# A two-block transformer forward pass with attention heads and a 32-expert MoE

A Trainium2 kernel in Tile, and a series of changes to it. Each change is traced through the code, then its result is given.

The kernel runs two transformer blocks over 512 tokens; products of weights split into `hi` and `lo` float32r halves accumulate in eight PSUM banks tagged `acc`, `s`, `pv` and `t`. In `attention` and `chunk_attention`, `head` returns score steps, which fill the `e{i}` tiles, and the `pv` steps that transpose and multiply them; `interleave` merges one head's scores with the `pv` steps of the head before, and `Filler` weaves projection work between them. `tc.manual_schedule` fixes the PE order there, while Tile orders the other engines by tile dependencies and by free slots. The MoE gathers rows per expert by indirect DMA, and the generator `run` does gate, up and down projections, paused at yields so that neighbouring experts overlap. All experts but the last two scatter-add into `y2` in DRAM; the last two are added by matmuls with `pick`.

## The inputs

The reference program's inputs, by name, type and shape:

~~~text
x: float32 [1, 512, 1024]
c: float32 [1, 1024]
w_mod: float32 [2, 1024, 6144]
b_mod: float32 [2, 6144]
g_attn: float32 [2, 1024]
w_in: float32 [2, 1024, 3078]
diff_lambda: float32 [2, 4, 32]
subln_g: float32 [2, 64]
forget_bias: float32 [2, 6]
w_out: float32 [2, 1024, 1024]
g_mlp: float32 [2, 1024]
w_up: float32 [2, 1024, 5632]
conv_w: float32 [2, 3, 2816]
conv_b: float32 [2, 2816]
w_down: float32 [2, 2816, 1024]
g_final: float32 [1024]
mem_2: float32 [1, 256, 1024]
ln1_w_2: float32 [1, 1024]
w_in_2: float32 [1, 1024, 2560]
conv_w_2: float32 [1, 4, 512]
conv_b_2: float32 [1, 512]
rnn_wa_2: float32 [1, 8, 64, 64]
rnn_ba_2: float32 [1, 512]
rnn_wx_2: float32 [1, 8, 64, 64]
rnn_bx_2: float32 [1, 512]
rnn_lambda_2: float32 [1, 512]
rel_bias_2: float32 [1, 8, 257]
gn_rnn_w_2: float32 [1, 512]
gn_att_w_2: float32 [1, 512]
w_out_2: float32 [1, 1024, 1024]
ln2_w_2: float32 [1, 1024]
mem_norm_w_2: float32 [1024]
xq_w_2: float32 [1, 1024, 1024]
xk_w_2: float32 [1, 1024, 1024]
xv_w_2: float32 [1, 1024, 1024]
xo_w_2: float32 [1, 1024, 1024]
ln3_w_2: float32 [1, 1024]
router_group_w_2: float32 [1, 1024, 4]
router_group_b_2: float32 [1, 4]
router_expert_w_2: float32 [1, 4, 1024, 8]
router_expert_b_2: float32 [1, 4, 8]
expert_gate_w_2: float32 [1, 32, 1024, 512]
expert_up_w_2: float32 [1, 32, 1024, 512]
expert_down_w_2: float32 [1, 32, 512, 1024]
final_norm_w_2: float32 [1024]
~~~

## The kernel

This version passes the check below. Parts that the changes do not touch are left out, as marked.

~~~python
import math
from contextlib import ExitStack, contextmanager, nullcontext
import numpy as np
import concourse.bass as bass
import concourse.tile as tile
from concourse import mybir
F32 = mybir.dt.float32
F32R = mybir.dt.float32r
I32 = mybir.dt.int32
AF = mybir.ActivationFunctionType
ALU = mybir.AluOpType
PSUM = bass.MemoryType.PSUM
P = 128
T = 512
D = 1024
KD = D // P
NT = T // P
DFF = 2816
KF = DFF // P
HF = KF // 2
BIG = 1e30
WCH = 4 * 262
def ap_of(t, dims, off=0):
    return bass.AP(tensor=t.tensor, offset=t.offset + off, ap=[list(t.ap[0])] + [list(d) for d in dims])
def bcast(a, n):
    return bass.AP(tensor=a.tensor, offset=a.offset, ap=[[0, P], [1, n]])
AHEAD = 200
FU = 4
SHARE = [1.3] * 4 + [1.0] * 9 + [0.4]
LEAD = 6
MODS = [0] * 4 + [1] * 2 + [2] * 11
XA = [0, 2, 2, 2, 2, 0, 0, 0]
MA = [1] * 8 + [2] * 4
HALF = [slice(0, T // 2), slice(T // 2, T)]
def interleave(*lists):
    at = [((j + 0.5) / len(l) + 0.2 * (n > 0), n, f) for n, l in enumerate(lists) for j, f in enumerate(l)]
    return [f for _, _, f in sorted(at, key=lambda t: t[:2])]
class Filler:
    def __init__(self, pieces, total):
        self.pieces, self.total, self.n, self.marks = pieces, total, 0, set()
    def step(self):
        m = next(self.pieces, None)
        if m is None:
            return False
        self.n += 1
        if m is not True:
            self.marks.add(m)
        return True
    def upto(self, mark):
        while mark not in self.marks and self.step():
            pass
    def weave(self, bites, goal):
        n0, goal = self.n, goal * self.total
        for j, b in enumerate(bites):
            b()
            while self.n < n0 + (goal - n0) * (j + 1) / len(bites) and self.step():
                pass
    def rest(self):
        while self.step():
            pass
BANKS = dict(acc=2, s=2, pv=1, t=3)
class Norm:
    def __init__(self, B, nk, dim, scale=None, n=T, pool=None):
        self.B, self.nk, self.dim, self.scale, self.n, self.r = B, nk, dim, scale, n, None
        self.acc = (pool or B.tmp).tile([P, T], F32, tag="sqa", name="sqa", bufs=1)
        self.last = (pool or B.tmp).tile([P, T], F32, tag="sql", name="sql", bufs=1)
# ... lines 67 to 73 left out
    def sums(self, s):
        B = self.B
# ... lines 76 to 82 left out
    def early(self):
        self.r = [self.rstd(hf) for hf in range(2)]
    def rstd(self, hf=None):
        if hf is not None and self.r:
            return self.r[hf]
        s = slice(0, self.n) if hf is None else HALF[hf]
        return self.B.rsqrt(self.sums(s), self.dim, (s.stop - s.start) // P)
class Block:
    def __init__(self, tc, I, ctx):
        self.tc, self.nc, self.I = tc, tc.nc, I
        nc = self.nc
        self.const = ctx.enter_context(tc.tile_pool(name="const", bufs=1))
        self.vec = ctx.enter_context(tc.tile_pool(name="vec", bufs=2))
        self.ps = ctx.enter_context(tc.tile_pool(name="ps", bufs=1, space=PSUM))
# ... lines 97 to 104 left out
        self.identr = self.const.tile([P, P], F32R, name="identr")
        nc.vector.tensor_copy(self.identr, self.ident)
        self.ones = self.const.tile([P, P], F32, name="ones")
        nc.vector.memset(self.ones, 1.0)
        self.epsn = self.const.tile([P, 1], F32, name="epsn")
        nc.vector.memset(self.epsn, 1e-6)
        self.x = [self.xp.tile([P, T], F32, name=f"x{k}") for k in range(KD)]
    def pool(self, name, **kw):
        return self.tc.tile_pool(name=name, bufs=1, reuse_waits="tile", **kw)
    @contextmanager
    def extra(self):
        with self.pool("wx", side="right") as self.wx:
            yield
    def vload(self, name, shape):
        t = self.vec.tile(shape, F32, name="v_" + name, tag="v_" + name, bufs=1)
        self.nc.sync.dma_start(out=t, in_=self.I[name])
        return t
    def cload(self, name, shape, pool=None):
        t = (pool or self.const).tile(shape, F32, name="c_" + name)
        self.nc.sync.dma_start(out=t, in_=self.I[name])
        return t
    def wchunk(self, src, n, x=False):
        nc = self.nc
        raw = self.wp.tile([P, WCH], F32, tag="wr", name="wr", bufs=3)[:, :n]
        pool, nb = (self.wx, 3) if x else (self.wp, 3)
        hi = pool.tile([P, WCH], F32R, tag="wh", name="wh", bufs=nb)[:, :n]
        lo = pool.tile([P, WCH], F32R, tag="wl", name="wl", bufs=nb)[:, :n]
# ... lines 132 to 135 left out
    def split(self, src, hi, lo, hi_eng=None):
        nc = self.nc
        if hi_eng is nc.vector:
            nc.vector.tensor_copy(hi, src)
        else:
            nc.scalar.copy(hi, src)
        return nc.vector.tensor_sub(lo, src, hi)
    def mm3(self, ps, wh, wl, ah, al, first, last):
        mm = self.nc.tensor.matmul
        mm(ps, wh, ah, start=first, stop=False)
        mm(ps, wh, al, start=False, stop=False)
        mm(ps, wl, ah, start=False, stop=last)
    def acc_set(self, wide):
        self.turn, self.acc_tags = -1, ["acc", "acc", "s", "s", "pv", "t"] if wide else ["acc"]
    def bank(self, tag, name):
        return self.ps.tile([P, T], F32, tag=tag, name=name, bufs=BANKS[tag])
    def acc(self, name="acc"):
        self.turn += 1
        return self.bank(self.acc_tags[self.turn % len(self.acc_tags)], name)
    def pst(self, name="pt"):
        return self.bank("t", name)
    def wtile(self, src, kt_n, m=P, x=False):
        out = []
        for k0 in range(0, kt_n, 8):
# ... lines 160 to 163 left out
    def fm(self, ps, w, act, s=slice(0, T), ks=None):
        for k in range(len(w)) if ks is None else ks:
            ah, al = act[k]
            self.mm3(ps, *w[k], ah[:, s], al[:, s], k == 0, k == len(w) - 1)
    def linear_fm(self, src, act, kt_n, n=T):
        ps = self.acc()
        self.fm(ps[:, :n], self.wtile(src, kt_n), act, slice(0, n))
        return ps
    def fm_group(self, ws, act_of):
# ... lines 173 to 178 left out
        return pss
    def residual(self, srcs, act, kt_n, gate, norms, tail=0, pre=lambda: None, after=None, begun=()):
        nc = self.nc
        def done(n, ps, s):
# ... lines 183 to 206 left out
    def linear_tm(self, src, act, ntt=NT, n=256, ws=None, act_of=None):
# ... lines 208 to 210 left out
        for t0 in range(0, ntt, 2):
# ... lines 212 to 225 left out
            yield from pss
    def wtm(self, src, n=256, x=False):
        return [self.wchunk(src[kp], 4 * n, x) for kp in range(KD // 4)]
    def tt(self, name, n=T):
        return self.tmp.tile([P, T], F32, tag="t", name=name, bufs=5)[:, :n]
    def lnexp(self):
        self.nc.scalar.preload_act_table_set("natural_log_exp_and_others")
    def rsqrt(self, sums, dim, w, eps=None):
        nc = self.nc
        epst, epsv = (self.epsn, 1e-6) if eps is None else eps
        t = self.vec.tile([P, 4, w], F32, name="rs", tag=f"rs{w}", bufs=4)
# ... lines 237 to 244 left out
    def spread(self, r, name="R"):
        R = self.pst(name)
        for j in range(r.shape[1]):
            self.nc.tensor.transpose(R[:, j * P:(j + 1) * P], r[:, j:j + 1].to_broadcast([P, P]), self.ident)
        return R[:, :r.shape[1] * P]
    def hslot(self, k, n=T):
        return (self.hp.tile([P, T], F32R, tag=f"hh{k}", name="hh")[:, :n],
                self.hp.tile([P, T], F32R, tag=f"hl{k}", name="hl")[:, :n])
# ... lines 253 to 265 left out
    def gsplit(self, src, g, slot):
        nc = self.nc
        nc.scalar.activation(slot[0], src, AF.Identity, scale=g)
        nc.vector.scalar_tensor_tensor(slot[1], src, g, slot[0], op0=ALU.mult, op1=ALU.subtract)
    def spread_to(self, r, t):
        self.nc.scalar.copy(t, self.spread(r))
        return t
    def normed(self, norm, gain, shift=None, keep=None, ahead=AHEAD):
        slots = [self.hslot(k) for k in range(KD)]
        def act_of(hf):
            with self.tc.high_priority(offset=ahead):
                R = self.spread(norm.rstd(hf))
                for k in range(KD):
                    self.apply(k, self.x[k], HALF[hf], R, gain, shift, slots[k], keep)
            return slots
        return slots, act_of
    def mod_begin(self, layer):
        nc = self.nc
        mod = self.vec.tile([P, 48], F32, name="mod", tag="mod", bufs=2)
        bm = self.vec.tile([P, 48], F32, name="bm", tag="bm", bufs=2)
        nc.sync.dma_start(out=bm, in_=self.I["b_mod"][layer])
        return mod, bm
    def mod_part(self, layer, mod, bm, cols, pool=None):
        nc = self.nc
        for j in cols:
            if pool is None:
                w = self.wp.tile([P, WCH], F32, tag="wr", name="wm", bufs=3)[:, :D]
            else:
                w = pool.tile([P, D], F32, tag="wm", name="wm", bufs=4)
# ... lines 295 to 297 left out
    def score(self, i, pairs, bias, st, m=0):
        nc = self.nc
        n = (i + 1) * P
        ps = self.bank("s", "s")[:, :n]
        q = slice(i * P, (i + 1) * P)
        for a, (qs, ks) in enumerate(pairs):
            nc.tensor.matmul(ps, qs[:, q], ks[:, :n], start=a == 0, stop=a == len(pairs) - 1)
        e = self.at.tile([P, n], F32, tag=f"e{i}", name="e", bufs=2)
        lo, den = st[:, m, 0, i:i + 1], st[:, m, 1, i:i + 1]
# ... lines 307 to 310 left out
    def head(self, pairs, bias_of, v_of, out, lam=None, after=None, down=True):
        nc = self.nc
        st = self.at.tile([P, 2, 2, NT], F32, tag="st", name="st", bufs=4)
        p, two = {}, []
        def s(i, m):
            e = self.score(i, pairs[m], bias_of(i), st, m)
            two.append(e)
            if m < len(pairs) - 1:
                return
            nc.vector.reciprocal(st[:, :len(pairs), 1, i], st[:, :len(pairs), 1, i])
            p[i] = two[0]
            if lam is not None:
                nc.vector.tensor_mul(st[:, 1, 1, i:i + 1], st[:, 1, 1, i:i + 1], lam)
                nc.scalar.mul(e, e, st[:, 1, 1, i:i + 1])
                nc.vector.scalar_tensor_tensor(p[i], p[i], st[:, 0, 1, i:i + 1], e, op0=ALU.mult, op1=ALU.subtract)
            else:
                if i == NT - 1:
                    nc.scalar.mul(e, e, st[:, 0, 1, i:i + 1])
                else:
                    nc.vector.tensor_scalar(e, e, st[:, 0, 1, i:i + 1], None, op0=ALU.mult)
            two.clear()
        steps = [lambda i=i, m=m: s(i, m) for i in (reversed(range(NT)) if down else range(NT)) for m in range(len(pairs))]
        return steps, self.pv(p, v_of, out, after)
    def pv(self, p, v_of, out, after):
        nc = self.nc
        groups = [(0,), (1, 3), (2,)]
        at, hl, po = {}, {}, []
        def turn(g):
            pt, c = self.pst(), 0
            for j in g:
                at[j] = c
                for i in range(j, NT):
                    nc.tensor.transpose(pt[:, c:c + P], p[i][:, j * P:(j + 1) * P], self.ident)
                    c += P
            ph = self.at.tile([P, T], F32R, tag="ph", name="ph", bufs=2)[:, :c]
            pl = self.at.tile([P, T], F32R, tag="pl", name="pl", bufs=2)[:, :c]
            self.split(pt[:, :c], ph, pl)
            hl[g] = (ph, pl)
        def product(g):
            if not po:
                po.append(self.bank("pv", "pv"))
            for h in hl[g]:
                for j in g:
                    n = (NT - j) * P
                    nc.tensor.matmul(po[0][:, j * P:], v_of(j), h[:, at[j]:at[j] + n], start=j == 0 and h is hl[g][0],
                                     stop=h is hl[g][1] and j == groups[-1][-1])
        def end():
            product(groups[2])
            t = self.tt("ot")[:64]
            nc.scalar.copy(t, po[0][64:128, :])
            nc.vector.tensor_add(out, po[0][0:64, :], t)
            if after is not None:
                after()
        def mid(a):
            turn(groups[a])
            product(groups[a - 1])
        return [lambda: turn(groups[0]), lambda: mid(1), lambda: mid(2), end]
    def tm_pieces(self, groups, ntt=NT):
# ... lines 369 to 371 left out
        for gi, (src, n, act, each, end, more) in enumerate(groups):
            ws = ws if ws is not None else self.wtm(src, n)
            nws = None
            for tt in range(ntt):
                s = slice(tt * P, (tt + 1) * P)
                ps = self.acc()[:, :n]
                for k in range(KD):
                    wh, wl = ws[k // 4]
# ... lines 380 to 403 left out
    def operands(self, qk, kind, qscale, out, mark, second=None):
# ... lines 405 to 407 left out
        op = lambda: self.at.tile([P, T], F32R, tag="op", name="op", bufs=self.nop)
        S = []
        def turned(a):
            pt = self.pst()
            for tt in range(NT):
                nc.tensor.transpose(pt[:, tt * P:(tt + 1) * P], qk[tt][:, a * P:(a + 1) * P], self.ident)
            return pt
# ... lines 415 to 440 left out
    def rope(self, ps, d, cs):
# ... lines 442 to 444 left out
        t1 = self.at.tile([P, 256], F32, tag="qk", name="qk", bufs=6)
        t2 = self.at.tile([P, 256], F32, tag="rp", name="rp2", bufs=2)
# ... lines 447 to 454 left out
    def qk_copy(self, ps, r=None):
        t = self.at.tile([P, 256], F32, tag="qk", name="qk", bufs=6)
        if r is None:
            self.nc.scalar.copy(t, ps[:, :256])
        else:
            self.nc.vector.tensor_scalar(t, ps[:, :256], r, None, op0=ALU.mult)
        return t
# ... lines 462 to 469 left out
def first_block(B, debug=None):
    with B.pool("const1") as c1:
        return first_block_(B, c1, debug)
def memory_kv(B, pool, load_x, mods, early, nxt):
    nc, I = B.nc, B.I
    kd, vd = B.kd, B.vd
    gm = pool.tile([P, KD], F32, name="gm")
    nc.sync.dma_start(out=gm, in_=I["mem_g"])
    mt = [pool.tile([P, 256], F32, name=f"m{k}") for k in range(KD)]
# ... lines 479 to 483 left out
    for k in range(KD):
        mn.append((pool.tile([P, 256], F32R, name=f"mh{k}"), pool.tile([P, 256], F32R, name=f"ml{k}")))
        B.gsplit(mt[k], gm[:, k:k + 1], mn[k])
    r = pool.tile([P, 2], F32, name="rm")
    nc.vector.tensor_copy(r, nm.rstd())
    R = B.spread_to(r, pool.tile([P, 256], F32, name="Rm"))
    def buf():
        return pool.tile([P, 256], F32, tag="kv", name="kv", bufs=4)
# ... lines 492 to 508 left out
def first_block_(B, const, debug):
    tc, nc, I = B.tc, B.nc, B.I
    B.scb = const.tile([P, D], F32, name="scb")
    B.epss = const.tile([P, 1], F32, name="epss")
    nc.vector.memset(B.epss, 1e-5)
    mods, gains = {}, {}
    def begin(layer):
        mod, bm = mods[layer] = B.mod_begin(layer)
        g1 = B.vec.tile([P, KD], F32, name="g1", tag="g1")
        g2 = B.vec.tile([P, KD], F32, name="g2", tag="g2")
# ... lines 519 to 521 left out
    def gain(layer, a):
        gs = B.vec.tile([P, KD], F32, name="gs", tag="gs")
        j = 8 + 24 * a
        nc.vector.scalar_tensor_tensor(gs, mods[layer][0][:, j:j + 8], 1.0, gains[layer][a], op0=ALU.add, op1=ALU.mult)
        return gs
# ... lines 527 to 536 left out
    def some(n):
        B.mod_part(0, *mods[0], left[:n], pool)
        del left[:n]
    def load_x(n):
        for k in xs[:n]:
            nc.sync.dma_start(out=B.x[k], in_=I["xT"][k])
            nm.add(k, B.x[k], slice(0, T))
        del xs[:n]
# ... lines 545 to 557 left out
    for layer in range(2):
        lam_init = 0.8 - 0.6 * math.exp(-0.3 * layer)
        mod, bm = mods[layer]
        cw = B.vec.tile([P, KF, 4], F32, name="cw", tag="cw")
        nc.sync.dma_start(out=cw, in_=I["conv"][layer])
        sg = B.vec.tile([P, 1], F32, name="sg", tag="sg")
        nc.sync.dma_start(out=sg, in_=I["subln"][layer])
        fb = B.vec.tile([P, 6], F32, name="fb", tag="fb")
        nc.sync.dma_start(out=fb, in_=bcast(I["fbias"][layer:layer + 1], 6))
        lp = B.vec.tile([P, 4, 32], F32, name="lp", tag="lp")
        nc.sync.dma_start(out=lp.rearrange("p a b -> p (a b)"), in_=bcast(I["lam"][layer], 128))
        lt = B.vec.tile([P, 64], F32, name="lt", tag="lt")
        lv = B.vec.tile([P, 4], F32, name="lv", tag="lv")
# ... lines 571 to 584 left out
        def late(n):
            B.mod_part(layer, mod, bm, todo[:n])
            del todo[:n]
        with B.pool("op") as op:
            o = [op.tile([P, T], F32, name=f"o{k}") for k in range(KD)]
# ... lines 590 to 607 left out
        if layer == 1:
            c2 = wb.enter_context(B.pool("c2", side="right"))
            gf = B.vec.tile([P, KD], F32, name="gf", tag="gf", bufs=1)
            nc.sync.dma_start(out=gf, in_=I["g_final"])
            if debug is None:
                gg = B.vec.tile([P, KD], F32, name="gg", tag="gg", bufs=1)
# ... lines 614 to 616 left out
        with B.pool("mlp") as mp:
            z = {}
            for f in range(KF):
# ... lines 620 to 623 left out
                y = mp.tile([P, T], F32, tag="y", name="y", bufs=2)
# ... lines 625 to 633 left out
                zh = mp.tile([P, T], F32R, tag=f"zh{f % HF}", name="zh")
                zl = mp.tile([P, T], F32R, tag=f"zl{f % HF}", name="zl")
# ... lines 636 to 672 left out
def attention(B, layer, h, first, o, lam, sg, fb, late, w_out):
    tc, nc, I, at = B.tc, B.nc, B.I, B.at
    w = I["w_qkv"][layer]
    B.acc_set(False)
    strip_of = lambda i: B.strip[:, T - (i + 1) * P:]
    bbias_of = lambda i: B.bbias[:, T - (i + 1) * P:]
    V, qk, QK, st = {}, {}, {}, {}
    fz = at.tile([P, NT, 6], F32, tag="fz", name="fz", bufs=1)
    def decayed(f, S, M2, S2):
        nc.gpsimd.tensor_copy(S2[:64], S[:64])
        nc.gpsimd.tensor_copy(S2[64:66], B.ones[64:66, :1].to_broadcast([2, T]))
        nc.scalar.copy(M2[64:66], st["f"][f // 4][32 * (f % 4):32 * (f % 4) + 2])
        return S2[:66], M2[:66]
    def unit(u):
        qk[u], QK[u] = [], []
        def each(tt, ps):
            if u < 5:
# ... lines 690 to 695 left out
        def end():
            return B.operands(qk[u], "A" if u < 2 else "B", -(32 ** -0.5) if u < 2 else -0.125, QK[u], f"q{u}",
                              (lambda j, *a: decayed(2 * u - 10 + j, *a)) if u >= 5 else None)
        src = I["w_c0"][layer] if u == FU else w[u - (u > FU)]
        return src, 262 if u == FU else 256, h, each, end, (lambda: forget_rows(B, fz, st)) if u == FU else list
    def values(c):
        def each(tt, ps):
            if tt == 0:
                V[c] = [at.tile([P, 4, 2, 64], F32R, tag=f"v{j}", name="v", bufs=2) for j in range(NT)]
            B.v_split([ps], V[c][tt:])
        return w[7 + c], 256, h, each, lambda: [lambda: f"v{c}"], list
    def head(hd):
        u, s = hd // 2, hd % 2
        v = lambda j: V[hd // 4][j][:, hd % 4]
        out = o[u][s * 64:(s + 1) * 64]
        if u < 2:
            return B.head(QK[u][2 * s:2 * s + 2], strip_of, v, out, lam, down=False)
        return B.head([QK[u][s]], bbias_of if u < 5 else strip_of, v, out, down=hd > 4)
    oh, begun = [], []
    def ends():
        def ready(k):
            oh.append(B.hslot(k))
            B.split(o[k], *oh[k])
        for k in range(6):
            ready(k)
        yield True
        for n in range(3):
            begun.append((B.acc() if n < 2 else B.bank("s", "s"), B.wtile(w_out[n], KD)))
            for k in range(6):
                B.fm(*begun[n], oh, ks=[k])
                yield True
            if n == 1:
                yield "o6"
                ready(6)
                for a in range(2):
                    B.fm(*begun[a], oh, ks=[6])
                    yield True
        B.fm(*begun[2], oh, ks=[6])
        yield True
    def pieces():
        yield from B.tm_pieces([unit(1), unit(2), values(1), unit(3), unit(4), values(2), unit(5), unit(6),
                                values(3), unit(7)])
        yield from ends()
    for tt, ps in enumerate(first):
        u0 = unit(0) if tt == 0 else u0
# ... lines 741 to 743 left out
    for tt, ps in enumerate(B.linear_tm(v0[0], h)):
        v0[3](tt, ps)
        for f in turns[tt * len(turns) // NT:(tt + 1) * len(turns) // NT]:
            f()
    with tc.manual_schedule(engines={mybir.EngineType.PE}):
        fill = Filler(pieces(), 192)
        left, more = [], []
        for _ in range(LEAD):
            fill.step()
        for g in range(17):
            if g < 16:
                if g % 2 == 0 and g:
                    fill.upto(f"q{g // 2}")
                steps, rest = head(g)
            else:
                steps, rest = [], []
            if g % 4 == 1:
                fill.upto(f"v{g // 4}") if g > 1 else None
# ... lines 762 to 769 left out
def subln(B, o, sg):
# ... lines 771 to 781 left out
    def scale():
        w = st["w"]
        R = B.pst("R")
        for j in range(NT):
            nc.tensor.transpose(R[:, j * P:(j + 1) * P], w[:, j * P:(j + 1) * P], B.ident)
        nc.vector.scalar_tensor_tensor(o, o, sg, R, op0=ALU.mult, op1=ALU.mult)
    return [sums, scale]
def forget_rows(B, fz, st):
    nc, at = B.nc, B.at
    sm = lambda nm, dt=F32: at.tile([P, NT, 6], dt, tag=nm, name=nm, bufs=1)
# ... lines 792 to 803 left out
    def sums():
        ps = B.pst()[:, :NT * 6]
        nc.tensor.matmul(ps, B.ltri, f2(st["lf"]), start=True, stop=False)
        nc.tensor.matmul(ps, B.ones, f2(st["le"]), start=False, stop=True)
        hl.extend((sm("fh", F32R), sm("fl")))
        B.split(ps, f2(hl[0]), f2(hl[1]))
# ... lines 810 to 816 left out
    def rows(g):
# ... lines 818 to 820 left out
        r = at.tile([P, T], F32R, tag=f"fr{g}", name="fr", bufs=1)
# ... lines 822 to 826 left out
def second_block_dense(B, first, h3, debug=None):
# ... lines 828 to 831 left out
    with ExitStack() as xs:
        xa = xs.enter_context(B.pool("xa"))
        kh, vm = [], []
        for k in range(KD):
            t = B.tt("kf", 256)
            nc.sync.dma_start(out=t, in_=B.kd[k])
            kh.append((xa.tile([P, 256], F32R, name=f"kh{k}"), xa.tile([P, 256], F32R, name=f"kl{k}")))
            B.split(t, *kh[k])
        for j in range(2):
            vm.append((xa.tile([P, D], F32R, name=f"vmh{j}"), xa.tile([P, D], F32R, name=f"vml{j}")))
# ... lines 842 to 846 left out
        R = B.spread_to(nm.rstd(), xa.tile([P, T], F32, name="R2"))
        q = []
        for n in range(KD):
# ... lines 850 to 852 left out
            q.append((xa.tile([P, T], F32R, name=f"qh{n}"), xa.tile([P, T], F32R, name=f"ql{n}")))
# ... lines 854 to 856 left out
        for hd in range(4):
            es = []
            st = xa.tile([P, 2, NT], F32, tag="st", name="st", bufs=4)
            for i in range(NT):
# ... lines 861 to 866 left out
                e = xa.tile([P, 256], F32, tag=f"e{i}", name="e", bufs=2)
# ... lines 868 to 870 left out
            r = xa.tile([P, NT], F32, tag="r", name="r", bufs=4)
# ... lines 872 to 875 left out
            for j in range(2):
# ... lines 877 to 879 left out
                ph = xa.tile([P, T], F32R, tag=f"ph{j}", name="ph", bufs=2)
                pl = xa.tile([P, T], F32R, tag=f"pl{j}", name="pl", bufs=2)
# ... lines 882 to 894 left out
def mixer2(B, first):
# ... lines 896 to 900 left out
    r12 = B.vec.tile([P, 2, NT], F32, name="r12", tag="r12", bufs=1)
    r1, r12 = r12[:, 0], r12[:, 1]
    nc.vector.tensor_copy(r1, n1.rstd())
    q = B.vec.tile([P, NT], F32, name="q", tag="q12", bufs=1)
# ... lines 905 to 908 left out
    sp = B.vec.tile([P, 4, 4], F32, name="sp", tag="sp")
# ... lines 910 to 917 left out
    def hl(pool, nm, n=4):
        return [(pool.tile([P, T], F32R, name=f"{nm}h{f}"), pool.tile([P, T], F32R, name=f"{nm}l{f}")) for f in range(n)]
    with B.pool("ym") as ym:
        yr, ya = hl(ym, "yr"), hl(ym, "ya")
        Rr = ym.tile([P, T], F32, name="Rr")
        with B.pool("rn") as rn:
            R1 = B.spread_to(r1, rn.tile([P, T], F32, name="R1"))
            R12 = B.spread_to(r12, rn.tile([P, T], F32, name="R12"))
            wgt = {}
            for f in range(4):
                wg = rn.tile([P, 2, P], F32, name="wg", tag="wg", bufs=2)
                wgt[f] = (rn.tile([P, 2, P], F32R, name=f"wgh{f}"), rn.tile([P, 2, P], F32R, name=f"wgl{f}"))
# ... lines 930 to 934 left out
            rt = lambda nm: rn.tile([P, T], F32, name=nm)
            xcs, rs, us, ts, xg = [], [], [], [], []
            def linear(f):
                t = rn.tile([P, T], F32, tag="xr", name="xr", bufs=2) if f < 4 else rt(f"g{f}")
                nc.vector.tensor_mul(t, B.linear_fm(I["w_in2"][f], h, KD), R12)
                return t
# ... lines 941 to 947 left out
            def gates(f):
                xc, r, i, t = xcs[f], rt(f"r{f}"), rt(f"i{f}"), rt(f"t{f}")
                xh = rn.tile([P, T], F32R, tag="xh", name="xh", bufs=1)
                xl = rn.tile([P, T], F32R, tag="xl", name="xl", bufs=1)
# ... lines 952 to 968 left out
            with tc.issue_after(last.ins):
                B.lnexp()
                for f in range(4):
                    xc, r, i, t = xcs[f], rs[f], us[f], ts[f]
                    l = rn.tile([P, T], F32, tag="l", name="l", bufs=2)
# ... lines 974 to 998 left out
        def part(n, a, y, R):
            ps = B.acc()
            B.fm(ps, B.wtile(I["w_out2"][n][:, a * T:(a + 1) * T], 4), y)
            t = B.tt("yo")
            nc.vector.tensor_mul(t, ps, R)
            nc.vector.tensor_add(B.x[n], B.x[n], t)
# ... lines 1005 to 1007 left out
        Ra = B.spread_to(na.rstd(), ym.tile([P, T], F32, name="Ra"))
# ... lines 1009 to 1015 left out
def chunk_attention(B, at, h, r12, gn, ya, nr, Rr, st):
# ... lines 1017 to 1019 left out
    def unit(u):
        qk[u], QK[u] = [], []
        return (w[u], 256, h, lambda tt, ps: qk[u].append(B.qk_copy(ps, r12[:, tt:tt + 1])),
                lambda: B.operands(qk[u], "B", -0.125, QK[u], f"q{u}"), list)
    def values(c):
        def each(tt, ps):
            if tt == 0:
                V[c] = [at.tile([P, 4, 2, 64], F32R, tag=f"v{j}", name="v", bufs=2) for j in range(NT)]
            B.v_split([ps], V[c][tt:], r12[:, tt:tt + 1])
        return w[4 + c], 256, h, each, lambda: [lambda: f"v{c}"], list
    def head(hd):
        u, s = hd // 2, hd % 2
        if s == 0:
            Y[u] = at.tile([P, T], F32, tag="y", name="y", bufs=2)
        sb = at.tile([P, T], F32, tag="strip", name="strip", bufs=2)
        nc.sync.dma_start(out=sb, in_=I["rel"][hd])
        nc.vector.tensor_scalar(sb, sb, -1.0, None, op0=ALU.mult)
        nc.vector.memset(sb[0:64, T - 64:], BIG)
        def after():
            if u == 0:
                B.spread_to(nr.rstd(), Rr)
                st["na"] = Norm(B, 4, 512)
            st["na"].add(u, Y[u], slice(0, T))
            B.gsplit(Y[u], gn[:, 4 + u:5 + u], ya[u])
        return B.head([QK[u][s]], lambda i: sb[:, T - (i + 1) * P:],
                      lambda j: V[hd // 4][j][:, hd % 4], Y[u][s * 64:(s + 1) * 64], after=after if s else None)
    u0, v0 = unit(0), values(0)
    for tt, ps in enumerate(B.linear_tm(u0[0], h)):
        u0[3](tt, ps)
    turns = u0[4]()
    for tt, ps in enumerate(B.linear_tm(v0[0], h)):
        v0[3](tt, ps)
        for f in turns[tt * len(turns) // NT:(tt + 1) * len(turns) // NT]:
            f()
    with tc.manual_schedule(engines={mybir.EngineType.PE}):
        fill = Filler(B.tm_pieces([unit(1), unit(2), values(1), unit(3)]), 72)
        left = []
        for g in range(9):
            steps, rest = [], []
            if g < 8:
                if g % 2 == 0 and g:
                    fill.upto(f"q{g // 2}")
                steps, rest = head(g)
            if g == 5:
                fill.upto("v1")
            fill.weave(interleave(steps, left), (g + 1) / 6)
            left = rest
        fill.rest()
NE = 32
CAP = 96
LAST = 2
NRAW = 15
NR1 = 13
NH = 3
NG = 2
NOV = 10
OOB = 4096.0
AX = mybir.AxisListType
class Router:
    def __init__(self, B, io, mp):
        nc, I = B.nc, B.I
        self.B = B
        wr = mp.tile([P, KD, 36], F32, name="wrt")
        self.wh = mp.tile([P, KD, 36], F32R, name="wrh")
        self.wl = mp.tile([P, KD, 36], F32R, name="wrl")
        nc.sync.dma_start(out=wr, in_=I["router_w"])
        B.split(wr, self.wh, self.wl)
        self.rb = mp.tile([P, 36], F32, name="rb")
# ... lines 1088 to 1090 left out
        self.tok = mp.tile([P, NT, 1], F32, name="tok")
        nc.sync.dma_start(out=self.tok, in_=I["tok"])
        self.slot = mp.tile([P, 1], F32, name="slot")
        nc.sync.dma_start(out=self.slot, in_=I["slot"])
        self.lt = mp.tile([P, P], F32, name="ltri")
        nc.sync.dma_start(out=self.lt, in_=I["ltri"])
        self.ltr = mp.tile([P, P], F32R, name="ltr")
        nc.vector.tensor_copy(self.ltr, self.lt)
        self.onesr = mp.tile([P, P], F32R, name="onesr")
        nc.vector.tensor_copy(self.onesr, B.ones)
        self.zero = mp.tile([P, NE], F32, name="zero")
        nc.vector.memset(self.zero, 0.0)
    def small(self, nm, *sh):
        return self.late.tile([P, NT] + list(sh), F32, name=nm)
# ... lines 1105 to 1114 left out
    def add(self, k, hl):
        if k == 0:
            self.ps = self.B.pst()[:36]
        self.B.mm3(self.ps, self.wh[:, k], self.wl[:, k], *hl, k == 0, k == KD - 1)
    def route(self, r, keep, late):
# ... lines 1120 to 1122 left out
        lg = mp.tile([36, T], F32, name="lg")
        self.first = nc.scalar.copy(lg, ps)
        pt = B.pst()[:, :NT * 36].rearrange("p (t n) -> p t n", t=NT)
        L = small("L", 36)
# ... lines 1127 to 1148 left out
        S = mp.tile([P, NT, NE], F32R, name="S")
        nc.vector.tensor_add(S, *self.OH)
        pf = mp.tile([P, NT + 1, NE], F32R, name="pf")
# ... lines 1152 to 1166 left out
        self.V = [(mp.tile([P, NT, 1, NE], F32R, name=f"V{k}"), small(f"W{k}", 2, NE)) for k in range(2)]
# ... lines 1168 to 1177 left out
        self.cnt = mp.tile([P, NE], F32, name="cnt")
        nc.vector.tensor_copy(self.cnt, pr[:, NT])
        hot = [mp.tile([P, CAP], F32R, name=f"A{a}") for a in range(8)]
# ... lines 1181 to 1190 left out
    def lists(self, p1, p2, n, pool, nm):
        nc = self.B.nc
        idx = pool.tile([CAP, n], I32, name=nm + "i")
        f = pool.tile([CAP, n], F32, name=nm + "f")
        w = pool.tile([CAP, 2, n], F32, name=nm + "w")
# ... lines 1196 to 1201 left out
ASSIGN = [(tt, k) for tt in range(NT) for k in range(2)]
def bc3(t, n):
    return t[:, :, None].to_broadcast([P, NT, n])
class Experts:
    def __init__(self, B, er, hd, y2, nr, nh, nw=2):
        self.B, self.er0, self.er, self.hd, self.y2, self.nr, self.nh, self.nw = B, er, er, hd, y2, nr, nh, nw
    i, nr1, hold = -1, 0, (None, None)
    def rows(self, pool, ng):
        self.gx = [pool.tile([CAP, D], F32, name=f"gx{i}") for i in range(ng)]
        for g in self.gx:
            self.B.nc.gpsimd.memset(g, 0.0)
    def gather(self, i, ix):
        self.B.nc.gpsimd.indirect_dma_start(out=self.gx[i], out_offset=None, in_=self.hd[:, :],
                                            in_offset=bass.IndirectOffsetOnAxis(ap=ix, axis=0),
                                            bounds_check=T - 1, oob_is_err=False)
    def raw(self):
        self.i += 1
        if self.i % (self.nr + self.nr1) < self.nr:
            return self.er0.tile([P, D], F32, tag="wr", name="ewr", bufs=self.nr)
        return self.er.tile([P, D], F32, tag="wr", name="ewr", bufs=self.nr1)
    def halves(self, raw):
        nc = self.B.nc
        hi = self.er.tile([P, D], F32R, tag="wh", name="ewh", bufs=self.nh)
        lo = self.er.tile([P, D], F32R, tag="wl", name="ewl", bufs=self.nh)
        a, b = (nullcontext() if i is None else self.B.tc.issue_after(i.ins) for i in self.hold)
        with a:
            nc.scalar.copy(hi, raw)
# ... lines 1229 to 1231 left out
    def load(self, src):
        raw = self.raw()
        self.B.nc.sync.dma_start(out=raw, in_=src)
        return self.halves(raw)
    def run(self, i, gu, dn, sidx, w, r, y=None, then=lambda: None):
        B, nc, wk = self.B, self.B.nc, self.wk
        mm = nc.tensor.matmul
        flat = lambda t: t.rearrange("p k n -> p (k n)")
        xh = wk.tile([P, KD, CAP], F32R, tag="xh", name="xh", bufs=self.nw)
        xl = wk.tile([P, KD, CAP], F32R, tag="xl", name="xl", bufs=self.nw)
        for a in range(2):
            pt = B.bank("t", "s")[:, :4 * CAP]
            for j in range(4):
                k = 4 * a + j
                nc.tensor.transpose(pt[:, j * CAP:(j + 1) * CAP], self.gx[i][:, k * P:(k + 1) * P],
                                    B.ident[:CAP, :CAP])
            s = slice(4 * a, 4 * a + 4)
            B.split(pt, flat(xh[:, s]), flat(xl[:, s]))
        then()
        pg, pu = B.acc()[:CAP], B.acc()[:CAP]
        for k in range(KD):
            if k == 2:
                yield
            wh, wlo = gu(k)
            for x, ww, last in ((xh, wh, False), (xh, wlo, False), (xl, wh, k == KD - 1)):
                first = k == 0 and ww is wh and x is xh
                mm(pg, x[:, k], ww[:, :T], start=first, stop=last)
                mm(pu, x[:, k], ww[:, T:], start=first, stop=last)
        z = wk.tile([CAP, T], F32, tag="z", name="z", bufs=self.nw)
        self.silu = nc.scalar.activation(z, pg, AF.Silu, scale=r)
        nc.vector.scalar_tensor_tensor(z, pu, r, z, op0=ALU.mult, op1=ALU.mult)
        yield
        pt = B.pst()[:, :4 * CAP]
        for j in range(4):
            nc.tensor.transpose(pt[:, j * CAP:(j + 1) * CAP], z[:, j * P:(j + 1) * P], B.ident[:CAP, :CAP])
        zh = wk.tile([P, 4, CAP], F32R, tag="zh", name="zh", bufs=self.nw)
        zl = wk.tile([P, 4, CAP], F32R, tag="zl", name="zl", bufs=self.nw)
        self.zl = B.split(pt, flat(zh), flat(zl))
        pd = [B.acc()[:CAP], B.acc()[:CAP]]
        for k in range(4):
            wh, wlo = dn(k)
            for x, ww, last in ((zh, wh, False), (zh, wlo, False), (zl, wh, k == 3)):
                first = k == 0 and ww is wh and x is zh
                for a in range(2):
                    mm(pd[a], x[:, k], ww[:, a * T:(a + 1) * T], start=first, stop=last)
        if y is not None:
            y.append([wk.tile([CAP, D], F32R, tag="y" + g, name="y" + g, bufs=LAST) for g in "hl"])
            for a in range(2):
                B.gsplit(pd[a], w, [t[:, a * T:(a + 1) * T] for t in y[-1]])
            yield
            return
        y = wk.tile([CAP, D], F32, tag="y", name="y", bufs=self.nw)
        for a in range(2):
            nc.scalar.mul(y[:, a * T:(a + 1) * T], pd[a], w)
        nc.gpsimd.indirect_dma_start(out=self.y2[:, :], out_offset=bass.IndirectOffsetOnAxis(ap=sidx, axis=0),
                                     in_=y, in_offset=None, bounds_check=T - 1, oob_is_err=False,
                                     compute_op=ALU.add)
        yield
def overflow(B, rt, ex, mp, hd, y2):
    tc, nc, I = B.tc, B.nc, B.I
    most = mp.tile([P, 1], F32, name="most")
    nc.vector.tensor_reduce(most, rt.cnt, axis=AX.X, op=ALU.max)
    mosti = mp.tile([P, 1], I32, name="mosti")
    nc.vector.tensor_copy(mosti, most)
    rv = nc.values_load(mosti[0:1, 0:1], min_val=0, max_val=T)
    with tc.If(rv > CAP):
        with tc.tile_pool(name="ov", bufs=1) as ov:
            one = Experts(B, ov, hd, y2, 1, 1, 1)
            one.gx = ex.gx[1:]
            ex = one
            ex.wk = ov
            nv, t1, cs = (ov.tile([P, NE], F32, name=f"ov{j}") for j in range(3))
            nc.vector.tensor_scalar(nv, rt.cnt, float(CAP), None, op0=ALU.is_gt)
# ... lines 1305 to 1308 left out
            o = lambda nm, *sh: ov.tile([P] + list(sh), F32, tag=nm, name=nm, bufs=1)
            for b in range(NOV):
# ... lines 1311 to 1333 left out
                wi = ov.tile([P, 12], I32, tag="wi", name="wi", bufs=1)
# ... lines 1335 to 1342 left out
                    def load(k):
                        raw = ex.raw()
                        nc.gpsimd.indirect_dma_start(
                            out=raw, out_offset=None, in_=src[:, :],
                            in_offset=bass.IndirectOffsetOnAxis(ap=wi[:, k0 + k:k0 + k + 1], axis=0))
                        return ex.halves(raw)
# ... lines 1349 to 1352 left out
def moe_block(B, dense, out):
    tc, nc, I = B.tc, B.nc, B.I
    with ExitStack() as cx:
        dr = cx.enter_context(tc.tile_pool(name="dr", bufs=1, space=bass.MemoryType.DRAM))
        hd = dr.tile([T, D], F32, name="hd")
        y2 = dr.tile([T, D], F32, name="y2")
# ... lines 1359 to 1361 left out
        def h3():
# ... lines 1363 to 1365 left out
            st["io"] = mp.tile([P, P], F32, name="io")
            st["rt"] = Router(B, st["io"], hs.enter_context(B.pool("rt", side="right")))
            h2 = h2s.enter_context(B.pool("h2", side="right"))
            gb = h2.tile([P, D], F32, name="gb")
            nc.sync.dma_start(out=gb, in_=bcast(I["ln3r"], D))
            def after(n):
                hl = [h2.tile([P, T], F32R, tag=f"n{a}", name="n", bufs=2) for a in "hl"]
# ... lines 1373 to 1379 left out
                if n % 2 == 0:
                    st["tm"] = [h2.tile([P, NT, 2 * P], F32, tag=g + "t", name=g + "t", bufs=1) for g in "xh"]
# ... lines 1382 to 1384 left out
                if n % 2:
                    c = slice((n - 1) * P, (n + 1) * P)
                    for d, t in ((hd, ht), (y2, xt)):
                        nc.gpsimd.dma_start(out=d.rearrange("(t p) d -> p t d", p=P)[:, :, c], in_=t)
            return after
        nm = dense(h3)
        mp, rt, io = (st[a] for a in ("mp", "rt", "io"))
        B.dense2.close()
        r = mp.tile([P, NT], F32, name="r3")
        with tc.high_priority(offset=AHEAD):
            nc.vector.tensor_copy(r, nm.rstd())
        B.dense.close()
        ex = st["ex"]
        ex.er, ex.nr1 = cx.enter_context(B.pool("er")), NR1
        ex.rows(ex.er, NG)
        late = hs.enter_context(B.pool("late"))
        with tc.high_priority(offset=AHEAD):
            idx, wl, slots = rt.route(r, mp, late)
        ex.hold = rt.first, rt.last
        h2s.close()
        overflow(B, rt, ex, late, hd, y2)
        hs.close()
        warm = mp.tile([P, 1], F32, name="warm")
        nc.scalar.activation(warm[:CAP], ex.gx[1][:, :1], AF.Silu)
        for e in range(NG):
            ex.gather(e, idx[:, e:e + 1])
        gu, dn = I["e_gu"], I["e_dn"]
        ws = ExitStack()
        wk = ws.enter_context(B.pool("wk"))
        ex.wk = wk
        def run(e, y=None):
            then = (lambda: ex.gather(e % NG, idx[:, e + NG:e + NG + 1])) if e + NG < NE else lambda: None
            return ex.run(e % NG, lambda k: ex.load(gu[e * D + k * P:e * D + (k + 1) * P, :]),
                   lambda k: ex.load(dn[e * T + k * P:e * T + (k + 1) * P, :]), idx[:, e:e + 1], wl[:, 0, e:e + 1],
                          wl[:, 1, e:e + 1], y, then)
        def rest():
            fw = ex.raw()
            nc.sync.dma_start(out=fw, in_=bcast(I["final_w"], D))
            xs = [ex.raw() for _ in range(NT)]
            for tt, t in enumerate(xs):
                nc.sync.dma_start(out=t, in_=y2[tt * P:(tt + 1) * P, :])
            return fw, xs
        pick, ys = [], []
        prev, now = None, run(0)
        next(now)
        for e in range(NE):
            next(now)
            ex.hold = None, None
            if e + 1 < NE:
                then = run(e + 1, ys if e + 1 >= NE - LAST else None)
                next(then)
            if e < NE - 2:
                next(now)
            elif e == NE - 1:
                next(prev)
                next(now)
            prev, now = now, then
        for e in range(NE - LAST, NE):
            sl = wk.tile([CAP, T], F32R, tag="pick", name="pick", bufs=LAST)
# ... lines 1444 to 1447 left out
        fw, xs = rest()
        with tc.issue_after(ex.silu.ins):
            B.lnexp()
        for tt in range(NT):
            s = xs[tt]
            sq = wk.tile([P, 2], F32, tag="fst", name="fst", bufs=4)
            for a in range(2):
                c = slice(a * T, (a + 1) * T)
                ps = B.acc()
                n = 0
                for sl, y in zip(pick, ys):
                    for t in y:
                        nc.tensor.matmul(ps, sl[:, tt * P:(tt + 1) * P], t[:, c], start=n == 0, stop=n == 2 * LAST - 1)
                        n += 1
                nc.vector.tensor_add(s[:, c], s[:, c], ps)
# ... lines 1463 to 1467 left out
def build(tc, I, out):
    with ExitStack() as ctx:
        dr = ctx.enter_context(tc.tile_pool(name="drm", bufs=1, space=bass.MemoryType.DRAM))
        B = Block(tc, I, ctx)
        B.kd = dr.tile([KD, P, 256], F32, name="kd")
        B.vd = dr.tile([2, P, D], F32, name="vd")
        first = first_block(B)
        moe_block(B, lambda h3: second_block_dense(B, first, h3), out)
def dump(B):
    for k in range(KD):
        B.nc.sync.dma_start(out=B.I["dbg"][k], in_=B.x[k])
def fm_layout(w):
    *b, K, N = w.shape
    w = w.reshape(*b, K // P, P, N // P, P)
    nb = len(b)
    return np.ascontiguousarray(w.transpose(*range(nb), nb + 2, nb + 1, nb, nb + 3)).reshape(*b, N // P, P, K)
def tm_layout(w, n=256):
    *b, K, N = w.shape
    w = w.reshape(*b, K // 512, 4, P, N // n, n)
    nb = len(b)
    return np.ascontiguousarray(w.transpose(*range(nb), nb + 3, nb, nb + 2, nb + 1, nb + 4)).reshape(
        *b, N // n, K // 512, P, 4 * n)
def col_layout(v):
    *b, N = v.shape
    v = v.reshape(*b, N // P, P)
    return np.ascontiguousarray(np.swapaxes(v, -1, -2))
def rope_const(dim):
    inv = (1.0 / (np.float32(10000.0) ** (np.arange(0, dim, 2, dtype=np.float32) / np.float32(dim)))).astype(np.float32)
    ang = (np.arange(T, dtype=np.float32)[:, None] * inv[None, :]).astype(np.float32)
    cos, sin = np.cos(ang), np.sin(ang)
    t = np.stack([np.concatenate([cos, cos], 1), np.concatenate([-sin, sin], 1)], 1)
    return np.ascontiguousarray(t.astype(np.float32).reshape(NT, P, 2, dim).transpose(1, 0, 2, 3))
# ... lines 1500 to 1508 left out
def layout1(i):
    f = np.float32
    A = {}
# ... lines 1512 to 1546 left out
def layout2(i):
    A = {}
# ... lines 1549 to 1573 left out
def layout3(i):
    f = np.float32
    A = {}
# ... lines 1577 to 1590 left out
def kernel(**inputs):
# ... lines 1592 to 1594 left out
    A = {**layout1(i), **layout2(i), **layout3(i)}
    nc = bacc.Bacc("TRN2", target_bir_lowering=False, num_devices=1)
    arrays, I = {}, {}
    for name, a in A.items():
# ... lines 1599 to 1601 left out
        I[name] = nc.dram_tensor(f"in_{name}_dram", a.shape, F32, kind="ExternalInput").ap()
    out = nc.dram_tensor("out_0_dram", (1, T, D), F32, kind="ExternalOutput").ap()
# ... lines 1604 to 1608 left out
~~~

## The check

Each version is built for the chip and then run in the instruction-level simulator with its race detector on. The run must end, and the outputs must be finite and agree with the reference within bounds. A version can fail by a data race (a PSUM bank conflict among them), a semaphore race, a deadlock, NaN or inf, wrong values, a read of memory that it has not written, or a refusal by the build. The simulator fills memory that was never written with NaN and refuses most reads of bytes that still belong to an earlier tile. Tile gives a tile its slot at its first write; tiles of one tag take their slots in the order in which the code first writes them, while other ready work may be reordered; a deadlock over slots is found when the kernel is built.

## Change 1, to the kernel above

~~~diff
--- before.py
+++ after.py
@@ -329,7 +329,7 @@
                 else:
                     nc.vector.tensor_scalar(e, e, st[:, 0, 1, i:i + 1], None, op0=ALU.mult)
             two.clear()
-        steps = [lambda i=i, m=m: s(i, m) for i in (reversed(range(NT)) if down else range(NT)) for m in range(len(pairs))]
+        steps = [lambda i=i, m=m: s(i, m) for i in range(NT) for m in range(len(pairs))]
         return steps, self.pv(p, v_of, out, after)
     def pv(self, p, v_of, out, after):
         nc = self.nc
~~~

The change makes `head` build its score steps for `i` ascending in every head, whatever `down` is passed. Two things are to be checked: whether each `e{i}` slot that a step waits for is released by transposes of the previous head's `pv` that the fixed PE order reaches before it blocks, and whether all of `p[0]` to `p[3]` are written before `turn(groups[0])` reads them.

With two maps (`u < 2`) a head has eight score steps against four `pv` steps. `interleave` keys them (j + 0.5) / 8 and (j + 0.5) / 4 + 0.2, so the PE order of steps (i,m) is (0,0), (0,1), (1,0), `turn(groups[0])`, (1,1), (2,0), `mid(1)`, (2,1), (3,0), `mid(2)`, (3,1). Each `e{i}` has two slots, and map 1 needs the previous head's `p[i]` to go. The last transpose of `p[0]` is in `turn(groups[0])`, of `p[1]` in `mid(1)`, of `p[2]` and `p[3]` in `mid(2)`. A waiting (i,1) holds one `s` bank, one further score uses the other, and the release follows. A one-map head, the only kind whose order this edit changes, takes one `e{i}` while only the previous head's is live, since the head before that was transposed a trip earlier.

`s` sets `p[i] = two[0]` at the last map of each `i`. `head` returns `steps` and the `pv` list apart, and `rest` waits for the next trip (`left = rest` in `chunk_attention`). All four entries then exist, and Tile makes every transpose wait for the writes of its tile, whichever `i` came first.

Verdict: it passes the check.

Result: the version passed the check.

## Change 2, to the kernel above

~~~diff
--- before.py
+++ after.py
@@ -1069,8 +1069,8 @@
 CAP = 96
 LAST = 2
 NRAW = 15
-NR1 = 13
-NH = 3
+NR1 = 11
+NH = 4
 NG = 2
 NOV = 10
 OOB = 4096.0
@@ -1248,9 +1248,11 @@
             s = slice(4 * a, 4 * a + 4)
             B.split(pt, flat(xh[:, s]), flat(xl[:, s]))
         then()
-        pg, pu = B.acc()[:CAP], B.acc()[:CAP]
+        yield
+        banks = [B.bank(t, "g") for t in ("acc", "s")]
+        pg, pu = (t[:CAP] for t in banks)
         for k in range(KD):
-            if k == 2:
+            if k in (2, 4, 6):
                 yield
             wh, wlo = gu(k)
             for x, ww, last in ((xh, wh, False), (xh, wlo, False), (xl, wh, k == KD - 1)):
@@ -1267,8 +1269,11 @@
         zh = wk.tile([P, 4, CAP], F32R, tag="zh", name="zh", bufs=self.nw)
         zl = wk.tile([P, 4, CAP], F32R, tag="zl", name="zl", bufs=self.nw)
         self.zl = B.split(pt, flat(zh), flat(zl))
-        pd = [B.acc()[:CAP], B.acc()[:CAP]]
+        yield
+        pd = pg, pu
         for k in range(4):
+            if k == 2:
+                yield
             wh, wlo = dn(k)
             for x, ww, last in ((zh, wh, False), (zh, wlo, False), (zl, wh, k == 3)):
                 first = k == 0 and ww is wh and x is zh
@@ -1426,19 +1431,28 @@
             return fw, xs
         pick, ys = [], []
         prev, now = None, run(0)
-        next(now)
-        for e in range(NE):
-            next(now)
-            ex.hold = None, None
-            if e + 1 < NE:
-                then = run(e + 1, ys if e + 1 >= NE - LAST else None)
-                next(then)
-            if e < NE - 2:
-                next(now)
-            elif e == NE - 1:
-                next(prev)
-                next(now)
-            prev, now = now, then
+        step = lambda g, n=1: [next(g) for _ in range(n)]
+        with tc.manual_schedule(engines={mybir.EngineType.PE}):
+            step(now, 3)
+            for e in range(NE):
+                step(now)
+                if e + 1 < NE:
+                    then = run(e + 1, ys if e + 1 >= NE - LAST else None)
+                    step(then)
+                step(now)
+                ex.hold = None, None
+                if e + 1 < NE:
+                    step(then)
+                    step(now)
+                    step(then)
+                    if e < NE - 2:
+                        step(now, 2)
+                else:
+                    step(prev)
+                    step(now)
+                    step(prev)
+                    step(now, 2)
+                prev, now = now, then
         for e in range(NE - LAST, NE):
             sl = wk.tile([CAP, T], F32R, tag="pick", name="pick", bufs=LAST)
             for tt in range(NT):
~~~

The change splits `run` at more yields, reuses `pg` and `pu` as `pd`, resizes `NR1` and `NH`, and drives the experts under a manual PE schedule. Two things are to be checked: whether the `step` calls finish every `run` in a PE order where each awaited `wh`, `wl` or bank slot is released earlier, and whether `pg` and `pu` are fully read before the `dn` matmuls overwrite them.

`run` now yields eight times: before the banks, at `k` 2, 4 and 6, after the `scalar_tensor_tensor`, after `self.zl`, at `k == 2` of `dn`, and at the end. Experts 0 to 29 get 3 + 3 + 2 steps, expert 30 gets six and its last two as `prev`, expert 31 gets 3 + 2 + 1 + 2. Each `wh`, `wl` pair is read by the six matmuls right behind its load, with no yield between, so a fifth pair waits only for matmuls already passed. Run e+2 takes its `acc` and `s` bank after run e reached its last yield, so two per tag suffice. In `er`, 11 + 2·4 tiles equal 13 + 2·3.

`AF.Silu` reads `pg` into `z`, and the `scalar_tensor_tensor` reads `pu` and `z`. The transposes read all of `z`, `B.split` turns `pt` into `zh`, and the first `dn` matmul reads `zh`. Tile waits at each link, so both banks are read out by then. `start=first` at `k == 0` makes each bank overwrite its gate or up sums, by the PSUM page of the Trainium skill.

Verdict: it passes the check.

Result: the version passed the check.

## Change 3, to the kernel above

~~~diff
--- before.py
+++ after.py
@@ -709,8 +709,8 @@
         v = lambda j: V[hd // 4][j][:, hd % 4]
         out = o[u][s * 64:(s + 1) * 64]
         if u < 2:
-            return B.head(QK[u][2 * s:2 * s + 2], strip_of, v, out, lam, down=False)
-        return B.head([QK[u][s]], bbias_of if u < 5 else strip_of, v, out, down=hd > 4)
+            return B.head(QK[u][2 * s:2 * s + 2], strip_of, v, out, lam)
+        return B.head([QK[u][s]], bbias_of if u < 5 else strip_of, v, out)
     oh, begun = [], []
     def ends():
         def ready(k):
~~~

The change drops the `down` arguments in `attention`, so every head there takes the default and builds its score steps for `i` descending. Two things are to be checked: whether `two` holds both maps of the same `i` when `lam` combines them, and whether each `e{i}` slot a step needs is released by transposes of the previous head's `pv` that the fixed PE order reaches in time.

In the comprehension `for m in range(len(pairs))` is innermost, so steps (i,0) and (i,1) are adjacent, and `two.clear()` closes each `i`. `two` thus holds both maps of one `i` when `lam` combines them.

Heads 0 to 3 have eight score steps against four `pv` steps. By the keys of `interleave` the PE order in head 1 is (3,0), (3,1), (2,0), `turn(groups[0])`, (2,1), (1,0), `mid(1)`, (1,1), (0,0), `mid(2)`. Tags `e3` and `e2` have two slots each: head 0's `p[i]` holds one, and map 0 of head 1 takes the other. The last transposes of `p[3]` and `p[2]` are both in `mid(2)`, where `j` is 2.

The score of (3,1) fills an `s` bank, but its `e3` write must wait for `mid(2)`, so the bank stays held. (2,1) holds the second `s` bank while its `e2` write waits for `mid(2)`. (1,0) needs a third bank of two, and its matmul stands ahead of `mid(1)` and `mid(2)` in the fixed order. The PE waits for `s`, `s` for `e3` or `e2`, and those for the PE.

Verdict: it deadlocks.

Result: the version deadlocked.

~~~text
DeadlockException: Deadlock detected!
Tile wh_1779 (needed by I-1782, InstTensorCopy from kernel.py::133) is waiting for a slot of tag 'wh' (without tag= or offset=, a tile's tag is its name) of pool 'wp' (bufs=3); all of that tag's slots are held by wh_1397, wh_1507, wh_1660.
Tile wr_2163 (needed by I-2166, InstDMACopy from kernel.py::132) is waiting for a slot of tag 'wr' (without tag= or offset=, a tile's tag is its name) of pool 'wp' (bufs=3); all of that tag's slots are held by wr_1778, wr_1925, wr_2030.
Tile e_1560 (needed by I-1561, InstCustomDveAnt from kernel.py::307) is waiting for a slot of tag 'e3' of pool 'at' (bufs=2); all of that tag's slots are held by e_1366, e_1528.
[cut]
~~~
